# A change to a kernel

A Trainium2 kernel in raw Bass. Each change is traced through the code before it is run; then its result is given, and at the end why.

## The inputs

From the reference program:

~~~python
D_MODEL = 1024
BATCH = 1
SEQ = 512
DEPTH = 1
GRID_W = 64
CTX_LEN = 256
EPS = 1e-6
ROPE_BASE = 10000.0
Q_BLOCK = 128
N_MOD = 6
S5_WIDTH = D_MODEL // 4
S5_GROUP = 16
S5_GROUPS = S5_WIDTH // S5_GROUP
S5_STATE = 64
S5_DT_MIN = 0.001
S5_DT_MAX = 0.1
DIFF_HEADS = 4
DIFF_HEAD_DIM = 64
DIFF_V_DIM = 2 * DIFF_HEAD_DIM
DIFF_QK_WIDTH = DIFF_HEADS * 2 * DIFF_HEAD_DIM
DIFF_WIDTH = DIFF_HEADS * DIFF_V_DIM
DIFF_SCALE = DIFF_HEAD_DIM ** -0.5
MLA_HEADS = 4
MLA_Q_RANK = D_MODEL // 4
MLA_KV_RANK = D_MODEL // 8
MLA_NOPE = 64
MLA_ROPE = 32
MLA_V = 64
MLA_WIDTH = MLA_HEADS * MLA_V
MLA_SCALE = (MLA_NOPE + MLA_ROPE) ** -0.5
MIX_WIDTH = S5_WIDTH + DIFF_WIDTH + MLA_WIDTH
IN_SIZES = (S5_WIDTH, DIFF_QK_WIDTH, DIFF_QK_WIDTH, DIFF_WIDTH, MLA_Q_RANK, MLA_KV_RANK, MLA_ROPE)
IN_WIDTH = sum(IN_SIZES)
MOE_GROUPS = 4
MOE_PER_GROUP = 8
MOE_EXPERTS = MOE_GROUPS * MOE_PER_GROUP
MOE_TOP_K = 2
MOE_HIDDEN = D_MODEL // 2
kernel_name = "hybrid_s5_diffattn_mla_hmoe_dit"
~~~

The reference program's inputs, by name, type and shape:

~~~text
x: float32 [1, 512, 1024]
c: float32 [1, 1024]
ctx: float32 [1, 256, 1024]
c_ctx: float32 [1024]
w_mod: float32 [1, 1024, 6144]
b_mod: float32 [1, 6144]
norm_mix_g: float32 [1, 1024]
norm_ffn_g: float32 [1, 1024]
w_in: float32 [1, 1024, 2208]
s5_a_re: float32 [1, 2, 16, 64]
s5_a_im: float32 [1, 2, 16, 64]
s5_log_step: float32 [1, 2, 16]
s5_b_re: float32 [1, 2, 16, 64, 16]
s5_b_im: float32 [1, 2, 16, 64, 16]
s5_c_re: float32 [1, 2, 16, 16, 64]
s5_c_im: float32 [1, 2, 16, 16, 64]
s5_d: float32 [1, 256]
s5_w_glu: float32 [1, 256, 256]
s5_b_glu: float32 [1, 256]
diff_lambda: float32 [1, 4, 64]
diff_subln_g: float32 [1, 128]
mla_q_norm_g: float32 [1, 256]
mla_w_uq: float32 [1, 256, 384]
mla_kv_norm_g: float32 [1, 128]
mla_w_ukv: float32 [1, 128, 512]
w_out: float32 [1, 1024, 1024]
moe_w_group: float32 [1, 1024, 4]
moe_b_group: float32 [1, 4]
moe_w_router: float32 [1, 1024, 32]
moe_b_router: float32 [1, 32]
moe_w1: float32 [1, 32, 1024, 512]
moe_w3: float32 [1, 32, 1024, 512]
moe_w2: float32 [1, 32, 512, 1024]
final_norm_g: float32 [1024]
~~~

## The kernel

This version passes the check below. Parts that the changes do not touch are left out, as marked.

~~~python
import math
from contextlib import ExitStack
import concourse.bass as bass
from concourse import mybir
F32 = mybir.dt.float32
I32 = mybir.dt.int32
ALU = mybir.AluOpType
ACT = mybir.ActivationFunctionType
AX = mybir.AxisListType
P = 128
D = 1024
KD = D // P
LAT, CTX = 512, 256
TOK = CTX + LAT
NT, NCT = TOK // P, CTX // P
NLT = LAT // P
GRID_W = 64
EPS = 1e-6
ROPE_BASE = 10000.0
S5W, GRP, NG, NS = 256, 16, 16, 64
NPAIR = NG // 2
CH = 8
NCH = TOK // CH
NCC = CTX // CH
NCL = LAT // CH
NPOW = CH + 1
KW = (2 * CH - 1) * GRP
DH, DHD = 4, 64
MH, MN, MR, MV = 4, 64, 32, 64
MQ = MN + MR
QRANK, KVRANK = 256, 128
DSCALE = DHD ** -0.5
MSCALE = MQ ** -0.5
LAM_INIT = 0.8 - 0.6 * math.exp(-0.3 * 0)
NE, EPG, NGR = 32, 8, 4
TOPK = 2
NTRI = LAT * TOPK // 65
NBLK = 3 * (NTRI + 3) + 2
SLOT_NONE = 65535
MAGIC = 1.5 * 2.0 ** 23
TWO_PI_DOWN = 6.283185
INV_2PI = 1.0 / (2.0 * math.pi)
R_C, R_CC, R_BMOD, R_GMIX, R_GFFN = 0, 8, 16, 64, 72
R_SD, R_BGLU, R_QN, R_KVN, R_SUB, R_ARE, R_AIM, NROW = 80, 82, 84, 86, 87, 88, 104, 120
M_SH, M_SC, M_G, F_SH, F_SC, F_G = range(6)
Z_Q, Z_K, Z_V, Z_M = 256, 768, 1280, 1792
Z_ALL = 2208
def stream_plan():
    mod = lambda group: [("mod", group, r) for r in range(KD // 2)]
    ins = [("in", Z_Q - S5W, S5W), ("in", Z_Q, 512), ("in", Z_K, 512), ("in", Z_M, Z_ALL - Z_M), ("in", Z_V, 512)]
    return mod(0) + ins + mod(1) + mod(2) + [("out", 0), ("out", 1)]
def build(nc, a, out):
    ctx = ExitStack()
    sems = {}
    def sem(name):
        if name not in sems:
            sems[name] = ctx.enter_context(nc.semaphore(name))
        return sems[name]
    class Chain:
        def __init__(self, eng, name):
            self.eng, self.sem, self.n = eng, sem(name), 0
        def __call__(self, ins):
            self.n += 1
            ins.then_inc(self.sem, 1)
            return ins
        def settle(self):
            self.eng.wait_ge(self.sem, self.n)
    with ctx:
        def sb(name, shape, dt=F32):
            return ctx.enter_context(nc.sbuf_tensor(name, shape, dt))
        RING = 3
        BIG = sb("BIG", [P, RING * 4096 + 6144 + 7168])
        W = BIG[:, 0:4096 * RING].rearrange("p (r n) -> p r n", r=RING)
        HTR = BIG[:, 12288:18432]
        QKV = sb("QKV", [P, 8192])
        MP = BIG[:, 18432:25600]
        S5Z = sb("S5Z", [P, 9984 + 1984 + 1024])
        S5R, ZR = S5Z[:, 0:9984], S5Z[:, 9984:11968]
        CST = sb("CST", [P, 3 * P])
        ident, ones, tri = CST[:, 0:P], CST[:, P:2 * P], CST[:, 2 * P:3 * P]
# ... lines 81 to 88 left out
        GM = sb("GM", [P, D])
# ... lines 90 to 95 left out
        sml = sb("sml", [P, 512])
# ... lines 97 to 106 left out
        QR = S5Z[:, 11968:12992].rearrange("p (b n) -> p b n", b=2)
# ... lines 108 to 116 left out
        PS = ctx.enter_context(nc.psum_tensor("PS", [P, 4096], F32))
        def bank(b, n=512, off=0):
            return PS[:, 512 * b + off:512 * b + off + n]
        hT = HTR[:, :].rearrange("p (k t) -> p k t", k=KD)
        xs = QKV[:, 0:6144].rearrange("p (t d) -> p t d", t=NT)
        QT = QKV[:, 0:2048].rearrange("p (h t) -> p h t", h=DH)
        KT = QKV[:, 2048:5120].rearrange("p (h t) -> p h t", h=DH)
        VV = QKV[:, 5120:8192].rearrange("p (t e) -> p t e", t=NT)
# ... lines 125 to 127 left out
        MQT = S5R[:, 0:2048].rearrange("p (h t) -> p h t", h=MH)
        MKT = S5R[:, 2048:5120].rearrange("p (h t) -> p h t", h=MH)
        MVV = S5R[:, 5120:6656].rearrange("p (t e) -> p t e", t=NT)
        sq = S5R[:, 6656:7168]
        ssq = S5R[:, 7168:7168 + DH * NLT]
        CQT = ZR[:, 0:1024].rearrange("p (k t) -> p k t", k=2)
        CKVT = ZR[:, 1024:1792]
        KR = ZR[:, 1792:1984].rearrange("p (t r) -> p t r", t=NT)
        UT = S5R[:, 0:1536].rearrange("p (h j c) -> p h j c", h=2, j=CH)
        UU = S5R[:, 1536:3072].rearrange("p (g c) -> p g c", g=NG)
        yacc = S5R[:, 3072:4096].rearrange("p (g c) -> p g c", g=NG)
        CL = S5R[:, 4096:6400].rearrange("p (r q k n) -> p r q k n", r=2, q=NPAIR, k=NPOW)
        PBT = S5R[:, 6400:8448].rearrange("p (r q s) -> p r q s", r=2, q=NPAIR)
        TPL = S5R[:, 6400:8448].rearrange("p (g m) -> p g m", g=NG)
        ECS = S5R[:, 8448:9984].rearrange("p (r q c) -> p r q c", r=2, q=NPAIR)
# ... lines 143 to 145 left out
        PB = MP[:, X0 + 2304:X0 + 4352].rearrange("p (r q i n) -> p r q i n", r=2, q=NPAIR, i=CH)
        ksb = ZR[0:2 * GRP, 512:1536].rearrange("p (q m) -> p q m", q=NPAIR)
        GG = MP[:, X0:X0 + 1536].rearrange("p (r q c) -> p r q c", r=2, q=NPAIR)
        gt1 = MP[:, X0 + 1536:X0 + 2304].rearrange("p (q c) -> p q c", q=NPAIR)
        gt2 = MP[:, X0 + 2304:X0 + 3072].rearrange("p (q c) -> p q c", q=NPAIR)
        HH = MP[:, X0 + 3072:X0 + 3072 + 2 * NPAIR * (NCH + 1)].rearrange("p (r q c) -> p r q c", r=2, q=NPAIR)
        BC = MP[:, 0:1024].rearrange("p (r q n) -> p r q n", r=4, q=16)
        cn = QR.rearrange("p b (i s) -> p (b i) s", i=4)
        YT = S5R[:, 6400:7424].rearrange("p (h j c) -> p h j c", h=2, j=CH)
        YG = S5R[:, 7424:8448].rearrange("p (h j c) -> p h j c", h=2, j=CH)
        yt1 = S5R[:, 8448:9472].rearrange("p (h j c) -> p h j c", h=2, j=CH)
        LP = MP[:, 6928:7072].rearrange("p (r q k) -> p r q k", r=2, q=NPAIR)
        EM = MP[:, 7072:7144].rearrange("p (q k) -> p q k", q=NPAIR)
        BBar = ZR[:, 0:512].rearrange("p (r q m) -> p r q m", r=2, q=NPAIR)
        XN = QKV[:, 0:4096].rearrange("p (t d) -> p t d", t=NLT)
        lane1 = QKV[:, 6144:7168].rearrange("p (k t l) -> p k t l", k=TOPK, t=NLT)
        blk1 = QKV[:, 7168:7168 + 3 * NLT * NBLK].rearrange("p (t c b) -> p t c b", t=NLT, c=3)
        GF = QKV[:, 4096:5120]
        fng = QKV[:, 5120:6144]
        ot1 = QKV[:, 6144:7168]
        hfT = HTR[:, 0:4096].rearrange("p (k t) -> p k t", k=KD)
        xhf = S5R[:, 0:4096].rearrange("p (t d) -> p t d", t=NLT)
        hg = MP[:, 6144:7168]
        hgT = QKV[:, 7168:8192].rearrange("p (k s) -> p k s", k=KD)
        ysb = QKV[:, 6144:7168]
        hid = GM[:, 0:512]
        hidT = GM[:, 512:1024].rearrange("p (k s) -> p k s", k=4)
        sg = wglu[:, :, :].rearrange("p k n -> p (k n)")
        rt = S5Z[:, 8192:11520]
        logit = rt[:, 0:144].rearrange("p (t e) -> p t e", t=NLT)
        mask = rt[:, 144:272].rearrange("p (t e) -> p t e", t=NLT)
        oneh = rt[:, 272:528].rearrange("p (k t e) -> p k t e", k=TOPK, t=NLT)
        emsk = rt[:, 528:656].rearrange("p (t e) -> p t e", t=NLT)
        ra = rt[:, 656:784].rearrange("p (t e) -> p t e", t=NLT)
        rb = rt[:, 784:912].rearrange("p (t e) -> p t e", t=NLT)
        tri_inc, tri128 = rt[:, 1000:1032], rt[:, 1032:1064]
        fb_b, hb_b = rt[:, 1064:1192], rt[:, 1320:1448]
        fqh, endv, tots = rt[:, 2304:2307], rt[:, 2308:2311], rt[:, 2312:2315]
        nbt, left = rt[:, 1196:1200], rt[:, 1448:1449]
        cmpf, cmpq, cmph = rt[:, 1740:1740 + NBLK], rt[:, 2320:2320 + NBLK], rt[:, 1200:1200 + NBLK]
        triI128, rest128 = rt[:, 1504:1536], rt[:, 1536:1568]
        tdb, opp128, qb_b = rt[:, 2384:2512], rt[:, 2512:2544], rt[:, 2544:2672]
        cum = rt[:, 1640:1736].rearrange("p (t e) -> p t e", t=NLT - 1)
        virt, three, less1, kk, not_q, is_h, not_f, in_mix, in_q, quart, vw, vq = (
            rt[:, (1800 if i < 4 else 2424) + 64 * i:(1800 if i < 4 else 2424) + 64 * i + NBLK] for i in range(12))
        n3q, nq, n3f, end_q, n_fq, n_all, cq, cf = (rt[:, 2060 + i:2061 + i] for i in range(8))
        wexp, last2, lanes = rt[:, 1568:1569], rt[:, 1570:1571], rt[:, 3200:3328]
        goh = rt[:, 1260:1276].rearrange("p (t g) -> p t g", t=NLT)
        gra = rt[:, 1276:1292].rearrange("p (t g) -> p t g", t=NLT)
        gidxf = rt[:, 1292:1308].rearrange("p (t g) -> p t g", t=NLT)
        junk = S5R[:, 8960:9984]
        junk2 = HTR[:, 4096:5120]
        rp = MP[:, 5648:6672].rearrange("p (i n) -> p i n", i=4)
        jk = MP[:, 6672:6928]
        wts = sb("wts", [P, 8, NLT])
        fcp = sb("fcp", [P, 2, KD])
        yk_of = [buf[:, 2048 * i:2048 * i + 2048].rearrange("p (k d) -> p k d", k=TOPK) for buf in (MP, HTR) for i in range(2)]
        def dram(name, shape, dt=F32):
            return nc.dram_tensor(name, shape, dt).ap()
        u_d = dram("u_d", [2 * P, CH, NCH])
        k_d = dram("k_d", [2, 2 * GRP, NPAIR, KW])
        y_d = dram("y_d", [2 * P, CH, NCL])
        xh_d = dram("xh_d", [LAT, D])
        pair_d = dram("pair_d", [TOPK * LAT + 1, D])
        perm_d = dram("perm_d", [2, D])
        plan = stream_plan()
        NL = len(plan)
        at = {what: n for n, what in enumerate(plan)}
        KH = KD // 2
        wbuf = [x.rearrange("p (m n) -> p m n", m=3) for x in (BIG[:, 0:12288], BIG[:, 12288:24576], S5Z[:, 0:12288])]
        def w13(side):
            return wbuf[side][:, 0:2].rearrange("p m (k h) -> p m k h", k=KD)
        def w2s(side):
            return wbuf[side][:, 2].rearrange("p (k d) -> p k d", k=4)
        def wslot(n, width=512):
            return W[:, n % RING, 0:KD * width].rearrange("p (k n) -> p k n", k=KD)
        def mslot(n):
            return W[:, n % RING, :].rearrange("p (k n) -> p k n", k=2)
        U_ORDER = (0, 2, 1, 3)
        ztiles = [("u", h) for h in U_ORDER]
        ztiles += [("q", t) for t in range(NCT, NT)] + [("k", t) for t in range(NT)] + [("m", t) for t in range(NT)]
# ... lines 227 to 234 left out
        NHD = DH + MH
# ... lines 236 to 254 left out
        def used(n):
            what = plan[n]
            if what[0] == "out":
                return sem("op"), 2 * NLT
            if what[0] == "in":
                kind = "uqkvm"[[Z_Q - S5W, Z_Q, Z_K, Z_V, Z_M].index(what[1])]
                return sem("z"), max(i for w, i in zi.items() if w[0] == kind) + 1
            return sem("mod_used"), KD // 2 * what[1] + what[2] + 1
        block = ctx.enter_context(nc.Block())
        @block.sync
        def _(sp):
            sp.dma_start(rows[R_C:R_C + 8], a["c"][0].rearrange("(r e) -> r e", e=P)).then_inc(sem("c_in"), 16)
            sp.dma_start(rows[R_CC:R_CC + 8], a["c_ctx"].rearrange("(r e) -> r e", e=P)).then_inc(sem("c_in"), 16)
            def load_tokens(t):
                src = a["ctx"][0, t * P:(t + 1) * P, :] if t < NCT else a["x"][0, (t - NCT) * P:(t - NCT + 1) * P, :]
                sp.dma_start(xs[:, t, :], src).then_inc(sem(f"tile_in{t}"), 16)
            for n, what in enumerate(plan):
                if n == 2:
# ... lines 273 to 276 left out
                if what == ("out", 1):
                    sp.wait_ge(sem("scores"), unit0[DH * NLT])
                    for t in range(NLT):
                        sp.dma_start(XN[:, t, :], a["x"][0, t * P:(t + 1) * P, :]).then_inc(sem("xr_in"), 16)
                    sp.dma_start(GF, a["b_mod"][0][F_G * D:(F_G + 1) * D].partition_broadcast(P)).then_inc(sem("gf_in"), 16)
                if what[0] == "mod":
# ... lines 283 to 292 left out
            sp.wait_ge(sem("b6"), six_n[("o", DH - 1)] + 1)
            sp.dma_start(fng, a["final_norm_g"].partition_broadcast(P)).then_inc(sem("fng_in"), 16)
            def load13(e, side, m, piece):
                src = a["moe_w1" if m == 0 else "moe_w3"][0]
                src = src[e:e + 1] if isinstance(e, int) else src[bass.ds(e, 1)]
                src = src.rearrange("e (p k) n -> p (e k) n", k=KD)[:, KH * piece:KH * (piece + 1), :]
                sp.dma_start(w13(side)[:, m, KH * piece:KH * (piece + 1), :], src).then_inc(sem(f"w13_in{piece}{side}"), 16)
            def load2(e, side):
                src = a["moe_w2"][0]
                src = src[e:e + 1] if isinstance(e, int) else src[bass.ds(e, 1)]
                sp.dma_start(w2s(side).rearrange("p (m f) d -> p m (f d)", m=2),
                             src.rearrange("e (m p f) n -> p (e m) (f n)", m=2, f=2)).then_inc(sem(f"w2_in{side}"), 16)
# ... lines 305 to 323 left out
            def expert(b):
                return sp.value_load(btab[0:1, b:b + 1] if isinstance(b, int) else btab[0:1, bass.ds(b, 1)],
                                     min_val=0, max_val=NE - 1)
            def next13(b, side):
                e = expert(b)
                for piece in range(2):
                    if not isinstance(b, int) or b >= 3:
                        sp.wait_ge(sem("w13_used"), 2 * b + piece - 5)
                    for m in range(2):
                        load13(e, side, m, piece)
            def next2(b, side):
                e = expert(b)
                if not isinstance(b, int) or b >= 3:
                    sp.wait_ge(sem("w2_used"), b - 2)
                load2(e, side)
# ... lines 339 to 349 left out
            for t in range(NLT):
                for k in range(TOPK):
                    sp.dma_start(yk_of[t][:, k, :], pair_d[k * LAT + t * P:k * LAT + (t + 1) * P, :]).then_inc(
                        sem(f"tile_in{t}"), 16)
            for t in range(NLT):
                sp.wait_ge(sem("fin"), t + 1)
                sp.dma_start(out[0, t * P:(t + 1) * P, :], XN[:, t, :]).then_inc(sem("out_done"), 16)
            sp.wait_ge(sem("out_done"), 16 * NLT)
        @block.gpsimd
        def _(pool):
# ... lines 360 to 365 left out
            pool.affine_select(out=ident, in_=ident, compare_op=ALU.not_equal, fill=1.0, base=0,
                               pattern=[[-1, P]], channel_multiplier=1).then_inc(sem("ident"), 1)
            st(pool.affine_select(out=tri, in_=ones, compare_op=ALU.is_gt, fill=0.0, base=0,
                                  pattern=[[1, P]], channel_multiplier=-1))
# ... lines 370 to 393 left out
            def small(dst, src, name):
                pool.dma_start(dst, src).then_inc(sem(name), 16)
# ... lines 396 to 455 left out
            def hold(sm, count):
                pool.wait_ge(sm, count)
                if not isinstance(count, int):
                    cell = cells.setdefault(sm.name, len(cells) + 1)
                    pool.tensor_tensor(held[:, cell:cell + 1], held[:, 0:1], held[:, 0:1], ALU.add)
            def entry(b, c):
                return slots[:, b:b + 1, c] if isinstance(b, int) else slots[:, bass.ds(b, 1), c]
            def gather(b):
                pool.tensor_copy(gidx[:, :], entry(b, 0)).then_inc(sem("gidx"), 1)
                hold(sem("gidx"), b + 1)
                pool.indirect_dma_start(hg, None, xh_d, bass.IndirectOffsetOnAxis(gidx[:, 0:1], 0),
                                        bounds_check=LAT - 1, oob_is_err=False).then_inc(sem("hg_in"), 16)
            def scatter(b):
                if not isinstance(b, int):
                    hold(sem("y_sc"), 16 * b)
                pool.tensor_copy(sidx[:, :], entry(b, 1)).then_inc(sem("sidx"), 1)
                hold(sem("sidx"), b + 1)
                hold(sem("ysb"), 2 * b + 2)
                pool.indirect_dma_start(pair_d, bass.IndirectOffsetOnAxis(sidx[:, 0:1], 0), ysb, None,
                                        bounds_check=TOPK * LAT, oob_is_err=False).then_inc(sem("y_sc"), 16)
            gather(0)
            hold(sem("hg_tr"), 1)
# ... lines 478 to 492 left out
        def _(pe):
            mm, tr = pe.matmul, pe.transpose
            pe.wait_ge(sem("ident"), 1)
            pe.wait_ge(sem("c_in"), 32)
            tr(bank(1, R_BMOD), rows[0:R_BMOD, :], ident[0:R_BMOD, 0:R_BMOD]).then_inc(sem("c_t"), 1)
            def ring_wait(n):
                pe.wait_ge(sem(f"ring_in{n % RING}"), 16 * (n // RING + 1))
            def mod_rows(g, r, b):
                n = at[("mod", g, r)]
                ring_wait(n)
                for kk in range(2):
                    k = 2 * r + kk
                    for j in range(4):
                        ins = mm(PS[32 * j:32 * j + 32, 512 * b:512 * b + 512], silu_c[:, k, :],
                                 mslot(n)[:, kk, 512 * j:512 * j + 512], start=(k == 0), stop=(k == KD - 1))
                ins.then_inc(sem("mod_used"), 1)
            def turn_mod(g, b):
                pe.wait_ge(sem("modrow"), g + 1)
                for j in range(4):
                    ins = tr(bank(b, P, j * P), modrow_of[g][:, j * P:(j + 1) * P], ident)
                ins.then_inc(sem("modt"), 1)
            def turn_tokens(t):
                pe.wait_ge(sem("xh"), t + 1)
                if t >= 3:
                    pe.wait_ge(sem("hT_a"), t - 2)
                    pe.wait_ge(sem("hT_d"), t - 2)
                for k in range(KD):
                    ins = tr(bank(2 * (t % 3) + k // 4, P, (k % 4) * P), xs[:, t, k * P:(k + 1) * P], ident)
                ins.then_inc(sem("xh_tr"), 1)
            pe.wait_ge(sem("silu_c"), 1)
            mod_rows(0, 0, 6)
            pe.wait_ge(sem("rows_in"), 16 * 10)
            tr(bank(0, NROW), rows[0:NROW, :], ident[0:NROW, 0:NROW]).then_inc(sem("cols_t"), 1)
            pe.wait_ge(sem("lsb"), 1)
            tr(bank(7, 16), lsb[:, :, :].rearrange("p g s -> p (g s)"), ident[0:16, 0:16]).then_inc(sem("ls_t"), 1)
            mod_rows(0, 1, 6)
            for t in range(3):
# ... lines 530 to 535 left out
            def z_bank(w):
                n = zi[w]
                if n >= 4:
                    pe.wait_ge(sem("z_free"), n - 3)
                return bank(n % 4)
# ... lines 541 to 610 left out
            def s5_turn(d):
                pe.wait_ge(sem("pb"), d + 1)
                for c in range(4):
                    if c < 2:
                        pe.wait_ge(sem("ksb"), 2 * d + c + 1)
                    else:
                        pe.wait_ge(sem("pbt"), 4 * d + c - 1)
                    for j in range(4):
                        r, q = divmod(4 * c + j, NPAIR)
                        ins = tr(bank(6 + c % 2, P, j * P), PB[:, r, q].rearrange("p i n -> p (i n)"), ident)
                    ins.then_inc(sem("pb_t"), 1)
# ... lines 622 to 653 left out
            def gated():
                pe.wait_ge(sem("yg"), 1)
                pe.wait_ge(sem("small_in"), 16 * 7)
                pe.wait_ge(sem("yacc"), 4)
                for mo in range(2):
                    for k in range(2):
                        ins = mm(bank(6 + mo), wglu[:, k, mo * P:(mo + 1) * P], YG[:, k].rearrange("p j c -> p (j c)"),
                                 start=(k == 0), stop=(k == 1))
                ins.then_inc(sem("glu"), 1)
# ... lines 663 to 749 left out
            def turn_probs(b):
                pe.wait_ge(sem("pc"), b + 1)
                if b >= 1:
                    pe.wait_ge(sem("pt_out"), b)
                kind, h, t = blocks[b]
                src = pbuf[:, 2 * (b % 2) + (1 if kind == "d" else 0), :]
                for k in range(NT):
                    ins = tr(PS[:, 2048 + k * P:2048 + (k + 1) * P], src[:, k * P:(k + 1) * P], ident)
                ins.then_inc(sem("pt"), 1)
            def bank6(what):
                if six_n[what] >= 1:
                    pe.wait_ge(sem("b6_free"), six_n[what])
            def values(hd):
                pe.wait_ge(sem("pt_out"), 4 * hd + 4)
                bank6(("o", hd))
                for k in range(NT):
                    if hd < DH:
                        ins = mm(bank(6), VV[:, k, hd * P:(hd + 1) * P], pT[:, hd % 2, k, :], start=(k == 0), stop=(k == NT - 1))
                        continue
                    for j in range(2):
                        v0 = MV * (hd - DH - 1 + j)
                        ins = mm(PS[MV * j:MV * j + MV, 3072:3584], MVV[:, k, v0:v0 + MV], pT[:, j, k, :], start=(k == 0),
                                 stop=(k == NT - 1))
                ins.then_inc(sem("b6"), 1)
            def squares(h):
                bank6(("ss", h))
                pe.wait_ge(sem("sq"), h + 1)
                for t in range(NLT):
                    ins = mm(bank(6, 1, t), sq[:, t * P:(t + 1) * P], ones[:, 0:1], start=True, stop=True)
                ins.then_inc(sem("b6"), 1)
            def roots(h):
                bank6(("root", h))
                pe.wait_ge(sem("diag"), h + 1)
                mm(bank(6), ones, sq, start=True, stop=True).then_inc(sem("b6"), 1)
            def fill_in(b):
                what = fill[b]
# ... lines 786 to 791 left out
                else:
                    i = wides.index(what)
                    pe.wait_ge(sem("b7_free"), i + 1 + what[1] // F_G)
                    q = 32 * (2 * (what[1] % 2) + what[2])
                    mm(bank(7), ones[q:q + 1, :], modrow_of[what[1] // 2][q:q + 1, :], start=True, stop=True).then_inc(
                        sem("wide"), 1)
            scores(0)
# ... lines 799 to 812 left out
            def turn_normed(t):
                pe.wait_ge(sem("xhf"), t + 1)
                if t >= 2:
                    pe.wait_ge(sem("hfT_a"), t - 1)
                    pe.wait_ge(sem("hfT_d"), t - 1)
                for k in range(KD):
                    ins = tr(bank(4 + 2 * (t % 2) + k // 4, P, (k % 4) * P), xhf[:, t, k * P:(k + 1) * P], ident)
                ins.then_inc(sem("xhf_tr"), 1)
# ... lines 821 to 856 left out
            mm(ends[:, 2:3], ones[0:NE, 0:NE], fqh[0:NE, 0:1], start=False, stop=False)
            mm(ends[:, 2:3], ones[0:NE, 0:NE], fqh[0:NE, 1:2], start=False, stop=True).then_inc(sem("ends"), 1)
            mm(bank(6, P).rearrange("p (t e) -> p t e", t=NLT), fb_b[0:NE, :], tri128[0:NE, :].unsqueeze(1).to_broadcast([NE, NLT, NE]),
               start=False, stop=True)
# ... lines 861 to 864 left out
            mm(bank(6, NE, 192), hb_b[0:NE, :], tri128[0:NE, :], start=False, stop=True)
            mm(bank(6, NE, 224), hb_b[0:NE, :], ident[0:NE, 0:NE], start=True, stop=True).then_inc(sem("place"), 1)
            pe.wait_ge(sem("cmp"), 1)
            mm(PS[0:1, 3584:3584 + NBLK], ones[0:NE, 0:1], cmph[0:NE, :], start=True, stop=False)
            mm(PS[0:1, 3584:3584 + NBLK], wexp[0:NE, :], cmpq[0:NE, :], start=False, stop=False)
            mm(PS[0:1, 3584:3584 + NBLK], wexp[0:NE, :], cmpf[0:NE, :], start=False, stop=True).then_inc(sem("bt"), 1)
            for k in range(TOPK):
                pe.wait_ge(sem("spread"), k + 1)
# ... lines 873 to 880 left out
            def turn_rows(b):
                pe.wait_ge(sem("hg_in"), 16 * b + 16)
                if not isinstance(b, int) or b >= 1:
                    pe.wait_ge(sem("hgT_a"), b)
                    pe.wait_ge(sem("hgT_d"), b)
                for k in range(KD):
                    ins = tr(bank(k // 4, P, (k % 4) * P), hg.rearrange("p (q k) -> p k q", k=KD)[:, k, :], ident)
                ins.then_inc(sem("hg_tr"), 1)
            def up(b, size, side, nth):
                pe.wait_ge(sem("hgT_a"), b + 1)
                pe.wait_ge(sem("hgT_d"), b + 1)
                if not isinstance(b, int) or b >= 1:
                    pe.wait_ge(sem("hid"), b)
# ... lines 894 to 911 left out
            def turn_hid(b, size):
                pe.wait_ge(sem("hid"), b + 1)
                for k in range(4 if size == "full" else 2):
                    m, f = divmod(k, 2)
                    ins = tr(bank(4, P, k * P), hid[:, 256 * m:256 * m + 256].rearrange("p (q f) -> p f q", f=2)[:, f, :], ident)
                ins.then_inc(sem("hid_t"), 1)
            def down(b, size, side, nth):
                pe.wait_ge(sem("hidT"), b + 1)
                pe.wait_ge(sem(f"w2_in{side}"), 16 * nth)
                if not isinstance(b, int) or b >= 1:
                    pe.wait_ge(sem("ysb"), 2 * b)
                if size != "full":
                    for k in range(4):
                        for n in range(2):
                            ins = mm(PS[64 * n:64 * n + 64, 2560:3072], hidT[:, k % 2, 64 * (k // 2):64 * (k // 2) + 64],
                                     w2s(side)[:, k, 512 * n:512 * (n + 1)], start=(k == 0), stop=(k == 3))
                else:
                    for n in range(2):
                        for k in range(4):
                            ins = mm(bank(5 + n), hidT[:, k, :], w2s(side)[:, k, 512 * n:512 * (n + 1)], start=(k == 0), stop=(k == 3))
                ins.then_inc(sem("w2_used"), 1)
            def step(i, j, size, size_before):
                b, side = 3 * i - 2 + j, (1 + j) % 3
                up(b, size, side, i + 1 if j == 2 else i)
                turn_rows(b + 1)
                down(b - 1, size_before, j, i)
                turn_hid(b, size)
            turn_rows(0)
            up(0, "half", 0, 1)
            turn_rows(1)
            turn_hid(0, "half")
            with pe.Fori(1, mixed + 1) as i:
                step(i, 0, "half", "half")
                step(i, 1, "full", "half")
                step(i, 2, "quarter", "full")
            with pe.Fori(mixed + 1, small + 1) as i:
                for j in range(3):
                    step(i, j, "quarter", "quarter")
            with pe.Fori(small + 1, last + 1) as i:
                for j in range(3):
                    step(i, j, "half", "half")
            down(3 * last, "half", 0, last + 1)
        @block.scalar
        def _(act):
            A = nc.scalar.activation
            def small(dst, src, name):
                act.dma_start(dst, src).then_inc(sem(name), 16)
            def vec(ap, n):
                return ap.rearrange("(r e) -> r e", e=P)[0:n]
            small(rows[R_BMOD:R_BMOD + 48], vec(a["b_mod"][0], 48), "rows_in")
            act.wait_ge(sem("c_cols"), 1)
            A(silu_t[:, :], cols[:, 0:16], ACT.Sigmoid).then_inc(sem("sig_c"), 1)
            small(rows[R_GMIX:R_GMIX + 8], vec(a["norm_mix_g"][0], 8), "rows_in")
            small(rows[R_GFFN:R_GFFN + 8], vec(a["norm_ffn_g"][0], 8), "rows_in")
            small(rows[R_SD:R_SD + 2], vec(a["s5_d"][0], 2), "rows_in")
            small(rows[R_BGLU:R_BGLU + 2], vec(a["s5_b_glu"][0], 2), "rows_in")
            small(rows[R_QN:R_QN + 2], vec(a["mla_q_norm_g"][0], 2), "rows_in")
            small(rows[R_KVN:R_KVN + 1], vec(a["mla_kv_norm_g"][0], 1), "rows_in")
            small(rows[R_SUB:R_SUB + 1], vec(a["diff_subln_g"][0], 1), "rows_in")
            small(rows[R_ARE:R_ARE + 16], a["s5_a_re"][0].rearrange("d (q g) p -> (d q) (g p)", g=2), "rows_in")
            small(rows[R_AIM:R_AIM + 16], a["s5_a_im"][0].rearrange("d (q g) p -> (d q) (g p)", g=2), "rows_in")
            act.wait_ge(sem("consts"), 1)
            ajk = Chain(act, "act_steps")
            def root_ms(src, n, dst, what, jnk):
                ajk(A(jnk, src, ACT.Square, accum_out=dst))
                ajk.settle()
                A(dst, dst, ACT.Sqrt, scale=1.0 / n, bias=epsb[:, 0:1]).then_inc(sem(what), 1)
            def mod_copy(g, b):
                act.wait_ge(sem("mod_used"), KD // 2 * (g + 1))
                A(modrow_of[g], bank(b), ACT.Copy).then_inc(sem("modrow"), 1)
            def squares_of(t):
                act.wait_ge(sem(f"tile_in{t}"), 16)
                root_ms(xs[:, t, :], D, sml[:, t:t + 1], "x_ms", junk)
            act.wait_ge(sem("turns"), 1)
            A(turn[:, 2], turn[:, 0], ACT.Sin, scale=TWO_PI_DOWN).then_inc(sem("rope_t"), 1)
# ... lines 987 to 1004 left out
            def s5_tables(d):
                act.wait_ge(sem("ang"), d + 1)
                ang = (st2, st1)
                for r in range(2):
                    src = ang[r][:, 0:NPAIR * (NPOW + NCH)].rearrange("p (q m) -> p q m", q=NPAIR)
                    A(LP[:, r], src[:, :, 0:NPOW], ACT.Sin, scale=TWO_PI_DOWN)
                    A(ECS[:, r], src[:, :, NPOW:], ACT.Sin, scale=TWO_PI_DOWN)
                A(EM, EM, ACT.Exp).then_inc(sem("tabs"), 1)
# ... lines 1013 to 1034 left out
            def s5_evac_kernel(d):
                if d == 1:
                    act.wait_ge(sem("k_out"), 16)
                for c in range(2):
                    act.wait_ge(sem("kk"), 2 * d + c + 1)
                    A(ksb[:, 4 * c:4 * c + 4, :].rearrange("p q m -> p (q m)"), PS[0:2 * GRP, 512 * (6 + c):512 * (7 + c)], ACT.Copy).then_inc(
                        sem("ksb"), 1)
            def s5_evac_turned(d):
                for c in range(4):
                    act.wait_ge(sem("pb_t"), 4 * d + c + 1)
                    A(PBT[:, c // 2, 4 * (c % 2):4 * (c % 2) + 4].rearrange("p q s -> p (q s)"), bank(6 + c % 2), ACT.Copy).then_inc(
                        sem("pbt"), 1)
            def squares_of_m(t):
                act.wait_ge(sem("z"), zi[("m", t)] + 1)
                src = bank(zi[("m", t)] % 4)
                if t >= NCT:
                    ajk(A(jk[:, 0:QRANK], src[:, 0:QRANK], ACT.Square, accum_out=sml[:, 16 + t:17 + t]))
                    ajk.settle()
                ajk(A(jk[:, 0:KVRANK], src[:, QRANK:QRANK + KVRANK], ACT.Square, accum_out=sml[:, 24 + t:25 + t]))
                ajk.settle()
                if t >= NCT:
                    A(sml[:, 16 + t:17 + t], sml[:, 16 + t:17 + t], ACT.Sqrt, scale=1.0 / QRANK, bias=epsb[:, 0:1])
                A(sml[:, 24 + t:25 + t], sml[:, 24 + t:25 + t], ACT.Sqrt, scale=1.0 / KVRANK, bias=epsb[:, 0:1]).then_inc(
                    sem("m_ms"), 1)
# ... lines 1059 to 1103 left out
            def probs(b):
                kind, h, t = blocks[b]
                if b >= 2:
                    act.wait_ge(sem("pt"), b - 1)
                for m in range(2 if kind == "d" else 1):
                    u = unit0[b] + m
                    act.wait_ge(sem("nmax"), u + 1)
                    base = 1024 * (u % 2)
                    A(pbuf[:, 2 * (b % 2) + m, :], PS[:, base:base + TOK], ACT.Exp, bias=sml[:, 64 + u:65 + u],
                      scale=DSCALE if kind == "d" else MSCALE, accum_out=sml[:, 160 + u:161 + u]).then_inc(sem("probs"), 1)
            def probs_out(b):
                kind, h, t = blocks[b]
                hd = b // 4
                if hd >= 2:
                    act.wait_ge(sem("b6"), six_n[("o", hd - 2 if hd - 2 in outs else hd - 1)] + 1)
                act.wait_ge(sem("pt"), b + 1)
                A(pT[:, hd % 2, :, t * P:(t + 1) * P], PS[:, 2048:2048 + TOK].rearrange("p (k q) -> p k q", k=NT), ACT.Copy).then_inc(sem("pt_out"), 1)
            def head_out(hd):
                act.wait_ge(sem("b6"), six_n[("o", hd)] + 1)
                if hd < DH:
                    A(mix[:, 2 + hd, :], bank(6), ACT.Copy).then_inc(sem("b6_free"), 1)
                    if hd >= 1:
                        act.wait_ge(sem("b6"), six_n[("ss", hd - 1)] + 1)
                    act.wait_ge(sem("b6_free"), six_n[("o", hd)] + 1)
                    A(sq, mix[:, 2 + hd, :], ACT.Square).then_inc(sem("sq"), 1)
                else:
                    A(mix[:, 6 + (hd - DH) // 2, :], bank(6), ACT.Copy).then_inc(sem("b6_free"), 1)
# ... lines 1131 to 1156 left out
            act.wait_ge(sem("e_in"), 1)
            A(wts[:, 4, :], wts[:, 4, :], ACT.Exp).then_inc(sem("e_exp"), 1)
            act.wait_ge(sem("routed"), 1)
            act.wait_ge(sem("perm_in"), 16)
            mixed = act.value_load(btab[0:1, NBLK:NBLK + 1], min_val=0, max_val=NTRI) + 1
            small = act.value_load(btab[0:1, NBLK + 1:NBLK + 2], min_val=0, max_val=NTRI) + 2
            last = act.value_load(btab[0:1, NBLK + 2:NBLK + 3], min_val=0, max_val=NTRI) + 3
            def rows_T(b):
                act.wait_ge(sem("hg_tr"), b + 1)
                for k in range(4):
                    ins = A(hgT[:, k, :], bank(0, P, k * P), ACT.Identity, scale=fcp[:, 0, k:k + 1], bias=fcp[:, 1, k:k + 1])
                ins.then_inc(sem("hgT_a"), 1)
            def silu(b, size):
                act.wait_ge(sem("w13_used"), 2 * b + 2)
                if not isinstance(b, int) or b >= 1:
                    act.wait_ge(sem("hid"), b)
                if size == "quarter":
                    A(sg[64:128, 0:256], PS[0:64, 1024:1280], ACT.Silu).then_inc(sem("sg"), 1)
                else:
                    n = 256 if size == "half" else 512
                    A(sg[:, 0:n], bank(2, n), ACT.Silu).then_inc(sem("sg"), 1)
            def hidden_T(b, size):
                act.wait_ge(sem("hid_t"), b + 1)
                if not isinstance(b, int) or b >= 1:
                    act.wait_ge(sem("w2_used"), b)
                if size == "quarter":
                    for f in range(2):
                        ins = A(hidT[:, f, :].rearrange("p (x b) -> p x b", b=2)[:, :, 0], bank(4, 64, P * f + 64), ACT.Copy)
                    ins.then_inc(sem("hidT"), 1)
                else:
                    n = 2 if size == "half" else 4
                    A(hidT[:, 0:n, :].rearrange("p k s -> p (k s)"), bank(4, n * P), ACT.Copy).then_inc(sem("hidT"), 1)
            def step(b, size):
                silu(b, size)
                rows_T(b + 1)
                hidden_T(b, size)
            rows_T(0)
            step(0, "half")
            with act.Fori(1, mixed + 1) as i:
                for j, size in enumerate(("half", "full", "quarter")):
                    step(3 * i - 2 + j, size)
            with act.Fori(mixed + 1, small + 1) as i:
                for j in range(3):
                    step(3 * i - 2 + j, "quarter")
            with act.Fori(small + 1, last + 1) as i:
                for j in range(3):
                    step(3 * i - 2 + j, "half")
            for t in range(NLT):
                act.wait_ge(sem("x_out"), t + 1)
                root_ms(XN[:, t, :], D, sml[:, 40 + t:41 + t], "f_ms", junk2)
        @block.vector
        def _(dve):
            V = nc.vector
            st = Chain(dve, "dve_steps")
            tt, ts, stt, cp = V.tensor_tensor, V.tensor_scalar, V.scalar_tensor_tensor, V.tensor_copy
            def bc(ap, n, axis):
                x = ap.unsqueeze(axis)
                shape = list(x.shape)
                shape[axis] = n
                return x.to_broadcast(shape)
            def fraction(x, tmp):
                st(ts(tmp, x, MAGIC, MAGIC, ALU.add, ALU.subtract))
                st.settle()
                st(tt(x, x, tmp, ALU.subtract))
                st.settle()
            st(V.memset(silu_c[:, :, :], 0.0))
            st.settle()
            dve.wait_ge(sem("c_t"), 1)
            cp(cols[:, 0:R_BMOD], bank(1, R_BMOD)).then_inc(sem("c_cols"), 1)
            dve.wait_ge(sem("c_cols"), 1)
            dve.wait_ge(sem("sig_c"), 1)
            tt(silu_c[:, :, 0:2], silu_t[:, :].rearrange("p (v k) -> p k v", v=2),
               cols[:, 0:16].rearrange("p (v k) -> p k v", v=2), ALU.mult).then_inc(sem("silu_c"), 1)
            dve.wait_ge(sem("consts"), 1)
# ... lines 1231 to 1236 left out
            st(V.memset(none[0:1, 0:1], 0.0))
            st(V.memset(none[0:1, 1:2], float(TOPK * LAT + 1)))
            st.settle()
            for axis in range(2):
# ... lines 1241 to 1264 left out
            AREC, AIMC = cols[:, R_ARE:R_ARE + 16], cols[:, R_AIM:R_AIM + 16]
# ... lines 1266 to 1278 left out
            def mod_cols(g, chunks, b, freed):
                dve.wait_ge(sem("modt"), g + 1)
                c0, n = chunks
                j0 = c0 - 4 * g
                src = bank(b).rearrange("p (x j q) -> p j x q", x=4, j=4)[:, j0:j0 + n, :, 0:2]
                tt(modc[:, 4 * c0:4 * (c0 + n), :].rearrange("p (j x) v -> p j x v", j=n), src,
                   bc(cols[:, R_BMOD + 4 * c0:R_BMOD + 4 * (c0 + n)].rearrange("p (j x) -> p j x", j=n), 2, 3),
                   ALU.add).then_inc(sem(freed), 1)
# ... lines 1287 to 1315 left out
            def evacuate_u(n):
                h = U_ORDER[n]
                dve.wait_ge(sem("z"), n + 1)
                c0, nc_ = (0, 64) if h % 2 == 0 else (64, 32)
                cp(UT[:, h // 2, :, c0:c0 + nc_], bank(n, nc_ * CH).rearrange("p (c j) -> p j c", j=CH)).then_inc(
                    sem("z_free"), 1)
# ... lines 1322 to 1444 left out
            def s5_add(d):
                for h in range(2):
                    dve.wait_ge(sem("yy"), 2 * d + h + 1)
                    dst = yacc.rearrange("p (q g) c -> p q g c", g=2)[:, :, h, :]
                    src = bank(7 - h).rearrange("p (q c) -> p q c", q=NPAIR)
                    if d == 0:
                        cp(dst, src).then_inc(sem("yacc"), 1)
                    else:
                        tt(dst, src, dst, ALU.add).then_inc(sem("yacc"), 1)
# ... lines 1454 to 1570 left out
            def maxima(b):
                kind = blocks[b][0]
                for m in range(2 if kind == "d" else 1):
                    u = unit0[b] + m
                    dve.wait_ge(sem("scores"), u + 1)
                    base = 1024 * (u % 2)
                    st(V.tensor_reduce(sml[:, 112 + u:113 + u], PS[:, base:base + TOK], AX.X, ALU.max))
                    st.settle()
                    ts(sml[:, 64 + u:65 + u], sml[:, 112 + u:113 + u], -(DSCALE if kind == "d" else MSCALE), None,
                       ALU.mult).then_inc(sem("nmax"), 1)
            def combine(b):
# ... lines 1582 to 1595 left out
                st.settle()
                stt(p1, p1, sml[:, 209 + u:210 + u], p0, ALU.mult, ALU.add).then_inc(sem("pc"), 1)
            def diagonal(h):
                dve.wait_ge(sem("b6"), six_n[("ss", DH - 1) if h == 0 else ("root", h - 1)] + 1)
                tt(sq.rearrange("p (t n) -> p t n", t=NLT), bc(ident, NLT, 1), bc(ssq[:, NLT * h:NLT * h + NLT], P, 2),
                   ALU.mult).then_inc(sem("diag"), 1)
            maxima(0)
            for b in range(len(blocks)):
# ... lines 1604 to 1631 left out
                if what[0] == "root":
                    h = what[1]
                    dve.wait_ge(sem("b6"), six_n[what] + 1)
                    stt(mix[:, 2 + h, :], mix[:, 2 + h, :], sml[:, 494:495], bank(6), ALU.mult, ALU.mult).then_inc(
                        sem("b6_free"), 1)
                    if h + 1 < DH:
# ... lines 1638 to 1640 left out
            def add_mixer(t):
                for half in range(2):
                    c = slice(512 * half, 512 * half + 512)
                    i = 2 * t + half
                    dve.wait_ge(sem("op"), i + 1)
                    tmp = ot1[:, 512 * (i % 2):512 * (i % 2) + 512]
                    st(tt(tmp, bank(i % 4), GM[:, c], ALU.mult))
                    st.settle()
                    tt(XN[:, t, c], XN[:, t, c], tmp, ALU.add).then_inc(sem("xn"), 1)
            dve.wait_ge(sem("gfc"), 1)
            for t in range(NLT):
# ... lines 1652 to 1654 left out
                st.settle()
                ts(xhf[:, t, :], XN[:, t, :], sml[:, 36 + t:37 + t], None, ALU.mult).then_inc(sem("xhf"), 1)
                if t >= 1:
                    for t2 in ([t - 1] if t < NLT - 1 else [t - 1, t]):
# ... lines 1659 to 1705 left out
            first_max(goh, gl, NGR, wts[:, 2, :], gra)
            tt(gra, gl, bc(wts[:, 2, :], NGR, 2), ALU.subtract).then_inc(sem("g_in"), 1)
            e4 = emsk.rearrange("p t (g e) -> p (t g) e", g=NGR)
            st(ts(rb[:, :, 0:NGR], goh, 1e30, -1e30, ALU.mult, ALU.add))
# ... lines 1710 to 1722 left out
            tt(mask, oneh[:, 0], oneh[:, 1], ALU.add).then_inc(sem("mask"), 1)
            tt(wts[:, 4, :], wts[:, 6, :], wts[:, 5, :], ALU.subtract).then_inc(sem("e_in"), 1)
            dve.wait_ge(sem("mask"), 1)
            st(cp(cum[:, 0], mask[:, 0]))
# ... lines 1727 to 1856 left out
            ts(btab[:, 0:NBLK], PS[0:1, 3584:3584 + NBLK], float(NE - 1), None, ALU.min).then_inc(sem("routed"), 1)
            dve.wait_ge(sem("filled"), TOPK)
            got = bank(5, 2 * NBLK).rearrange("p (c b) -> p c b", c=2)
            empty, row = blk1[:, 0, 0, :], blk1[:, 0, 1, :]
# ... lines 1861 to 1863 left out
            st(stt(slots[lower, :, 0], empty[upper], none[upper, 0:1], got[upper, 0, :], ALU.mult, ALU.add))
            stt(slots[upper, :, 0], empty[lower], none[lower, 0:1], got[lower, 0, :], ALU.mult, ALU.add).then_inc(sem("slots"), 1)
            st(stt(row, empty, none[:, 1:2], got[:, 1, :], ALU.mult, ALU.add))
            st.settle()
            stt(slots[:, :, 1], row, -1.0, got[:, 0, :], ALU.add, ALU.add).then_inc(sem("slots"), 1)
            dve.wait_ge(sem("routed"), 1)
            dve.wait_ge(sem("perm_in"), 16)
            mixed = dve.value_load(btab[0:1, NBLK:NBLK + 1], min_val=0, max_val=NTRI) + 1
            small = dve.value_load(btab[0:1, NBLK + 1:NBLK + 2], min_val=0, max_val=NTRI) + 2
            last = dve.value_load(btab[0:1, NBLK + 2:NBLK + 3], min_val=0, max_val=NTRI) + 3
            def rows_T(b):
                dve.wait_ge(sem("hg_tr"), b + 1)
                for k in range(4, KD):
                    ins = ts(hgT[:, k, :], bank(1, P, (k - 4) * P), fcp[:, 0, k:k + 1], fcp[:, 1, k:k + 1], ALU.mult, ALU.add)
                ins.then_inc(sem("hgT_d"), 1)
            def hidden(b, size):
                dve.wait_ge(sem("sg"), b + 1)
                if size == "quarter":
                    tt(hid[64:128, 0:256], sg[64:128, 0:256], PS[64:128, 1024:1280], ALU.mult).then_inc(sem("hid"), 1)
                elif size == "half":
                    tt(hid[:, 0:256], sg[:, 0:256], bank(2, 256, 256), ALU.mult).then_inc(sem("hid"), 1)
                else:
                    tt(hid, sg, bank(3), ALU.mult).then_inc(sem("hid"), 1)
            def results(b, size):
                dve.wait_ge(sem("w2_used"), b + 1)
                if not isinstance(b, int) or b >= 1:
                    dve.wait_ge(sem("y_sc"), 16 * b)
                for n in range(2):
                    c = slice(512 * n, 512 * n + 512)
                    if size != "full":
                        r = slice(64 * n, 64 * n + 64)
                        tt(ysb[0:64, c], PS[r, 2560:3072], GF[r, c], ALU.mult).then_inc(sem("ysb"), 1)
                    else:
                        tt(ysb[0:64, c], PS[64:128, 2560 + 512 * n:3072 + 512 * n], GF[64:128, c], ALU.mult)
                        tt(ysb[64:128, c], PS[0:64, 2560 + 512 * n:3072 + 512 * n], GF[0:64, c], ALU.mult).then_inc(sem("ysb"), 1)
            def step(b, size, size_before):
                hidden(b, size)
                rows_T(b + 1)
                results(b - 1, size_before)
            rows_T(0)
            hidden(0, "half")
            rows_T(1)
            with dve.Fori(1, mixed + 1) as i:
                step(3 * i - 2, "half", "half")
                step(3 * i - 1, "full", "half")
                step(3 * i, "quarter", "full")
            with dve.Fori(mixed + 1, small + 1) as i:
                for j in range(3):
                    step(3 * i - 2 + j, "quarter", "quarter")
            with dve.Fori(small + 1, last + 1) as i:
                for j in range(3):
                    step(3 * i - 2 + j, "half", "half")
            results(3 * last, "half")
            def last_root(t):
                dve.wait_ge(sem("f_ms"), t + 1)
                V.reciprocal(sml[:, 44 + t:45 + t], sml[:, 40 + t:41 + t]).then_inc(sem("f_root"), 1)
            def finish(t):
                dve.wait_ge(sem("f_root"), t + 1)
                stt(XN[:, t, :], XN[:, t, :], sml[:, 44 + t:45 + t], fng, ALU.mult, ALU.mult).then_inc(sem("fin"), 1)
            dve.wait_ge(sem("fng_in"), 16)
            for t in range(NLT):
                dve.wait_ge(sem(f"tile_in{t}"), 16 + 16 * TOPK)
                y0, y1 = yk_of[t][:, 0, :], yk_of[t][:, 1, :]
                st(stt(XN[:, t, :], y0, wts[:, 0, t:t + 1], XN[:, t, :], ALU.mult, ALU.add))
                st.settle()
                stt(XN[:, t, :], y1, wts[:, 1, t:t + 1], XN[:, t, :], ALU.mult, ALU.add).then_inc(sem("x_out"), 1)
                if t >= 1:
                    last_root(t - 1)
                    finish(t - 1)
            last_root(NLT - 1)
            finish(NLT - 1)
_INS = ["x", "c", "ctx", "c_ctx", "w_mod", "b_mod", "norm_mix_g", "norm_ffn_g", "w_in", "s5_a_re", "s5_a_im",
        "s5_log_step", "s5_b_re", "s5_b_im", "s5_c_re", "s5_c_im", "s5_d", "s5_w_glu", "s5_b_glu", "diff_lambda",
        "diff_subln_g", "mla_q_norm_g", "mla_w_uq", "mla_kv_norm_g", "mla_w_ukv", "w_out", "moe_w_group",
        "moe_b_group", "moe_w_router", "moe_b_router", "moe_w1", "moe_w3", "moe_w2", "final_norm_g"]
def kernel(**inputs):
    import numpy as _np
    import concourse.bacc as _bacc
    from concourse import mybir as _mybir
    from concourse.bass_utils import run_bass_kernel_spmd as _run
    nc = _bacc.Bacc("TRN2", target_bir_lowering=False, num_devices=1)
    arrays, args = {}, {}
    for name in _INS:
        v = _np.ascontiguousarray(inputs[name])
        arrays[f"in_{name}"] = v
        args[name] = nc.dram_tensor(f"in_{name}", v.shape, _mybir.dt.from_np(v.dtype), kind="ExternalInput").ap()
    out = nc.dram_tensor("out", (1, LAT, D), F32, kind="ExternalOutput").ap()
    build(nc, args, out)
    r = _run(nc, [arrays], core_ids=[0])
    return r.results[0]["out"]
~~~

## The check

Each version is built for the chip and then run in the instruction-level simulator with its race detector on. The run must end, and the outputs must be finite and agree with the reference within bounds. A version can fail by a data race, a semaphore race, a deadlock, NaN or inf, wrong values, a read of memory that it has not written, or a refusal by the build. The simulator fills memory that was never written with NaN and refuses most reads of bytes that still belong to an earlier tile. The race detector takes semaphore waits and drains, with what follows from them, as order. Queue order serves between TensorE's matmuls and transposes, except in the row-tile case below; on another engine it does not order a compute instruction's write after an earlier compute instruction's read, whatever the distance. It also counts as data races, when nothing orders them, two engines on one PSUM bank and 32-partition quadrant, reads included; two matmuls from different row tiles of one tiling mode into one bank and quadrant; and two Pool instructions in which different Q7 cores both read or both write the same 16 partitions, the cores being counted from each operand's start partition. A wait on an engine's compute instruction covers its earlier compute instructions. Most reads of SBUF or PSUM bytes last written under another tensor's name are refused, padding included.

## Change 1, to the kernel above

~~~diff
--- before.py
+++ after.py
@@ -199,6 +199,7 @@
         jk = MP[:, 6672:6928]
         wts = sb("wts", [P, 8, NLT])
         fcp = sb("fcp", [P, 2, KD])
+        diag = GM[:, 0:1024].rearrange("p (t k m) -> p t k m", t=NLT, k=TOPK)
         yk_of = [buf[:, 2048 * i:2048 * i + 2048].rearrange("p (k d) -> p k d", k=TOPK) for buf in (MP, HTR) for i in range(2)]
         def dram(name, shape, dt=F32):
             return nc.dram_tensor(name, shape, dt).ap()
@@ -951,6 +952,20 @@
                 for j in range(3):
                     step(i, j, "half", "half")
             down(3 * last, "half", 0, last + 1)
+            pe.wait_ge(sem("hgT_a"), 3 * last + 2)
+            pe.wait_ge(sem("hgT_d"), 3 * last + 2)
+            pe.wait_ge(sem("ysb"), 6 * last + 2)
+            pe.wait_ge(sem("diag"), 1)
+            for t in range(NLT):
+                for n in range(2):
+                    mm(bank(2 * t + n), ident, XN[:, t, 512 * n:512 * n + 512], start=True, stop=False)
+            for t in range(NLT):
+                pe.wait_ge(sem(f"tile_in{t}"), 16 + 16 * TOPK)
+                for n in range(2):
+                    for k in range(TOPK):
+                        ins = mm(bank(2 * t + n), diag[:, t, k, :], yk_of[t][:, k, 512 * n:512 * n + 512],
+                                 start=False, stop=(k == TOPK - 1))
+                ins.then_inc(sem("x_out"), 1)
         @block.scalar
         def _(act):
             A = nc.scalar.activation
@@ -1203,7 +1218,7 @@
                     step(3 * i - 2 + j, "half")
             for t in range(NLT):
                 act.wait_ge(sem("x_out"), t + 1)
-                root_ms(XN[:, t, :], D, sml[:, 40 + t:41 + t], "f_ms", junk2)
+                root_ms(PS[:, D * t:D * t + D], D, sml[:, 40 + t:41 + t], "f_ms", junk2)
         @block.vector
         def _(dve):
             V = nc.vector
@@ -1919,19 +1934,18 @@
                 V.reciprocal(sml[:, 44 + t:45 + t], sml[:, 40 + t:41 + t]).then_inc(sem("f_root"), 1)
             def finish(t):
                 dve.wait_ge(sem("f_root"), t + 1)
-                stt(XN[:, t, :], XN[:, t, :], sml[:, 44 + t:45 + t], fng, ALU.mult, ALU.mult).then_inc(sem("fin"), 1)
+                stt(XN[:, t, :], PS[:, D * t:D * t + D], sml[:, 44 + t:45 + t], fng, ALU.mult, ALU.mult).then_inc(sem("fin"), 1)
+            for t in range(NLT):
+                for k in range(TOPK):
+                    ins = ts(diag[:, t, k, :], ident, wts[:, k, t:t + 1], None, ALU.mult)
+                    if (t, k) != (NLT - 1, TOPK - 1):
+                        st(ins)
+            st.settle()
+            ins.then_inc(sem("diag"), 1)
             dve.wait_ge(sem("fng_in"), 16)
             for t in range(NLT):
-                dve.wait_ge(sem(f"tile_in{t}"), 16 + 16 * TOPK)
-                y0, y1 = yk_of[t][:, 0, :], yk_of[t][:, 1, :]
-                st(stt(XN[:, t, :], y0, wts[:, 0, t:t + 1], XN[:, t, :], ALU.mult, ALU.add))
-                st.settle()
-                stt(XN[:, t, :], y1, wts[:, 1, t:t + 1], XN[:, t, :], ALU.mult, ALU.add).then_inc(sem("x_out"), 1)
-                if t >= 1:
-                    last_root(t - 1)
-                    finish(t - 1)
-            last_root(NLT - 1)
-            finish(NLT - 1)
+                last_root(t)
+                finish(t)
 _INS = ["x", "c", "ctx", "c_ctx", "w_mod", "b_mod", "norm_mix_g", "norm_ffn_g", "w_in", "s5_a_re", "s5_a_im",
         "s5_log_step", "s5_b_re", "s5_b_im", "s5_c_re", "s5_c_im", "s5_d", "s5_w_glu", "s5_b_glu", "diff_lambda",
         "diff_subln_g", "mla_q_norm_g", "mla_w_uq", "mla_kv_norm_g", "mla_w_ukv", "w_out", "moe_w_group",
~~~

### Trace

1. Hunks in order.
 - Layout: new name `diag` over `GM[:, 0:1024]`, shape [P, 4, 2, 128], the same bytes as `hid` (0:512) and `hidT` (512:1024).
 - PE tail: waits on `hgT_a`, `hgT_d`, `ysb`, `sem("diag")`; eight identity matmuls of `XN` into banks 0 to 7; then per t a wait on `tile_in{t}` and four matmuls `diag` x `yk_of[t]`, with `x_out` incremented by PE.
 - ACT tail: `root_ms` reads `PS[:, D*t:D*t+D]` in place of `XN`.
 - DVE `finish`: reads PSUM in place of `XN`.
 - DVE tail: eight `ts` writes fill `diag`, the last increments `sem("diag")`; the two `stt` per tile, with their `tile_in` waits, are removed; `last_root(t); finish(t)` now run in plain sequence.

2. Shapes. `diag` needs 4*2*128 = 1024 columns, which `GM` ([P, 1024]) has. No space is added. `diag[:, t, k, :]` is a 128x128 stationary operand, and `yk_of[t][:, k, 512n:512n+512]` is 512 fp32 wide, one bank. A diagonal stationary matrix is its own transpose, so the product scales row p by `wts[p, k, t]`. For t=0, n=1 the bank is 1; for t=2, n=0 it is 4; for t=3, n=1 it is 7. `PS[:, 1024t:1024t+1024]` covers banks 2t and 2t+1, matching the readers. The arithmetic is right.

3. Are the PSUM banks free when the identity matmuls start? Banks 0 and 1 were last used by `turn_rows(3*last+1)`. ACT's and DVE's `rows_T` run for b = 0 to 3*last+1, giving 3*last+2 increments each, which are exactly the two new waits. Banks 2 and 3 were read by `silu` and `hidden`; `turn_hid(3*last)` waited `hid` at 3*last+1, and `hidden` follows `sg`. Bank 4 was read by `hidden_T`, and `down(3*last)` waited `hidT`. Bank 5 (and 6, from "full" steps) was read by `results`: two `ysb` increments for each b from 0 to 3*last give 6*last+2, the new wait. Bank 7 was read for `btab`, before DVE's first `hidden`, which PE has waited on. All eight are released.

4. Accumulation. Each bank gets one `start=True` matmul, then two with `start=False`. The Trainium skill's PSUM page says that `first_mm` clears the bits of its own whole bank and that later matmuls without it add. The eight groups are in eight different banks, so no open group clears another.

5. Is the DVE write of `diag` safe against the old users of `GM`? `results(3*last)` waits `w2_used` at 3*last+1, met when `down(3*last)` is complete, so PE has read `hidT` and, earlier, `hid`. ACT wrote `hidT` before that `down` began. `wts` was written before the expert loop; the chain DVE `hid` to PE to `w2_used` to DVE orders those writes before the `ts` reads. This direction closes.

6. Does PE wait for the new `diag` writes? The wait is `pe.wait_ge(sem("diag"), 1)`. `sem(name)` returns the cached semaphore when the name exists: `if name not in sems`. Elsewhere on DVE, `diagonal(h)` ends in `ALU.mult).then_inc(sem("diag"), 1)`, and PE's `roots(h)` holds `pe.wait_ge(sem("diag"), h + 1)`. That is the same name and so the same semaphore.

7. Its values. `diagonal` for h = 0 raises it to 1, and `roots(3)` needs 4 before it can run; these come in the attention phase, before routing and the experts. No clear is printed. At the PE tail the count is therefore already 4 if all four heads are done, and at least 1 in any case. The wait for 1 is met by the first `diagonal` of attention. The new last `ts` takes it to 5, which nothing waits for. So this wait gives no order on the eight new writes.

8. Does some other wait give that order? PE's other tail waits: `hgT_a` is from ACT; the last `hgT_d` increment is from `rows_T(3*last+1)` on DVE, ahead of `results(3*last)`; `ysb` at 6*last+2 is met by the last multiply of `results`, also ahead of the first `ts`. `tile_in{t}` at 48 comes from SP loads of `pair_d`. Lines 339 to 349 on SP are left out, but anything they await from scatters goes back to `ysb`, with its last increment before the `ts` writes. DVE's increments after `results` are on `dve_steps`, `diag`, and then `f_root` and `fin`, which depend on `f_ms`, hence on `x_out`, which PE raises after the reads. `dve_steps` is DVE's own chain. No path runs from the `ts` writes to PE's matmuls.

9. First trip: t=0, n=0, k=0. PE reads `diag[:, 0, 0, :]` = `GM[:, 0:128]` once `tile_in0` reaches 48. DVE writes `GM[:, 0:128]` in its first `ts` after `results(3*last)`. The DMA round trip probably makes DVE finish first in time, but between DVE and PE the detector takes only waits and drains, with what follows from them, as order. Middle trip t=2, k=1 reads columns 640:768 and last trip t=3, k=1 reads 896:1024, each equally unordered.

10. Is it a semaphore race as well? All increments of `diag` are by DVE in its own order, and a wait for 1 is always met by the first. The increment is definite; it is merely the wrong event. The failure shows at the memory.

11. Remaining places. The last `ts` is left out of `st`, and `st.settle()` stands between it and its `then_inc`, which is attached to the same instruction object; seven chained increments are covered. `XN` is read by PE before `x_out` and overwritten by `finish(t)` after `f_root`, which follows `f_ms` and `x_out`: ordered. ACT reads banks 2t, 2t+1 after `x_out` at t+1, and DVE reads them after `f_ms`; PE is by then on other banks. `junk2` at `HTR[:, 4096:5120]` misses `yk_of` (0:4096). ACT and DVE may read two banks of PSUM in fp32, and `stt` has one PSUM tensor input. The removed `tile_in` waits on DVE are carried by PE through `x_out`.

12. Weighing. The bank releases, layout and arithmetic hold. The reused semaphore name leaves PE's reads of `GM` unordered with DVE's fresh writes on every schedule. No hang arises, since the wait passes too early, and values may even come out right in time. The forecast is a data race on the `GM` bytes.

Verdict before the run: it fails with a data race (chance of passing: 4 in 100).

### Result

The version failed with a data race.

~~~text
RaceCondition: Single-core race (core 0)
READ(GM) without proper synchronization with prior op WRITE(GM) which is DVE instruction #1130, but this READ is only synchronized with DVE instructions through #1129.
Prior Instruction I-5572 : DVE TensorScalarPtr out=[dt.float32@GM_set:[[1024, 128], [1, 128]]] in=[dt.float32@CST_set:[[384, 128], [1, 128]], dt.float32@wts_set:[[32, 128], [1, 1]]] op0=AluOpType.mult reverse0=False op1=AluOpType.bypass reverse1=False apply_transpose=False is_tensor_scalar_addr=False is_scalar_tensor_tensor=False is_tensor_tensor_scan=False negate_second_output=False  update:S[dve_steps]++1
Current Instruction I-3017 :  PE Matmult wait:S[tile_in0]>=48 out=[dt.float32@PS_set:[[4096, 128], [1, 512]]] in=[dt.float32@BIG_set+18432:[[25600, 128], [1, 512]], dt.float32@GM_set:[[1024, 128], [1, 128]]] start_tensor_calc=False stop_tensor_calc=False tile_size=(128, 128) tile_position=(0, 0) 
~~~

## Trying a fix

Steps 6 to 8 found this. I-5572, DVE #1130, is the first new `ts`; the read I-3017 is ordered only through #1129 and itself waits only `tile_in0` at 48. A semaphore of its own makes 1 mean the eight writes; attention's `diag` count stays untouched.

~~~diff
--- before.py
+++ after.py
@@ -956,5 +956,5 @@
             pe.wait_ge(sem("hgT_d"), 3 * last + 2)
             pe.wait_ge(sem("ysb"), 6 * last + 2)
-            pe.wait_ge(sem("diag"), 1)
+            pe.wait_ge(sem("wdiag"), 1)
             for t in range(NLT):
                 for n in range(2):
@@ -1942,5 +1942,5 @@
                         st(ins)
             st.settle()
-            ins.then_inc(sem("diag"), 1)
+            ins.then_inc(sem("wdiag"), 1)
             dve.wait_ge(sem("fng_in"), 16)
             for t in range(NLT):
~~~

`wdiag` rises only with the last of the eight `ts` writes, so PE's wait covers all of them. That DVE instruction depends on `w2_used` from the last `down`, which PE has issued before it waits, so no cycle forms. The patch adds one semaphore to a total that is partly unprinted. A second fault in the PSUM tail or its values could still show, but the bank releases and `XN` order recount well. Chance of passing: 90 in 100.

The patched version passed the check.

The run confirms that PE's wait on `wdiag` orders the eight `ts` writes before the reads of `GM`, and that no other fault was hidden behind the first; the patched version was not run on a chip. The patch cures the fault. It gives up no part of the change. PE needs the filled `diag` only before its first weighted matmul, while the wait stands where the change put it, before the eight identity matmuls. These read `ident` and `XN` and not `diag`, so they are held for the `ts` writes without need; the wait could stand after them. That placement was not run.

## Why change 1 failed

A wait for at least a count orders only the events needed to reach that count and what those cover, such as the engine's earlier compute instructions, and `sem(name)` returns one semaphore for one name, whichever phase asks for it. Before the change DVE weighted the rows itself in two `stt` steps, and `GM` held only `hid` and `hidT` in the tail, guarded by the `hid`, `hidT` and `w2_used` waits.

The Trainium skill's architecture page says engines run in parallel and synchronize only through semaphores, so on a chip PE could load stale `hid` or `hidT` data as weights. The DMA delay may hide it; a chip was not run.

The trace in hindsight. The forecast was right, by the right cause. Steps 6 to 8 decided it, and they hold. Recounted: `tile_in0` reaches 16 + 16 * 2 = 48; `hgT_a` and `hgT_d` reach 3 * last + 2; `ysb` reaches 6 * last + 2; eight `ts` give seven chained increments. The patched version's pass settles for the checker the bank releases of step 3 and the `XN` and `GM` reuse of steps 5 and 11, since those lines are unchanged. Step 7's count of four rests partly on left-out calls of `diagonal`, and step 8 argued around the unseen SP lines; the message confirms its conclusion. Step 9's guess that DVE finishes first in time was not tested.

To carry over. When a change adds a wait and an increment through a helper that caches semaphores by name, search the whole kernel for that name and add up the increments made before the new wait; a threshold that earlier increments already reach gives no order on the new work.
